# Splitting the last 512 output columns of the second token tile between VectorE, ScalarE and GpSimd, with separate stores

A Trainium2 kernel in raw Bass, reviewed for correctness before it was run.

## The reference

~~~python
import math
import jax, jax.numpy as jnp
from jax import lax
import numpy as np
D_MODEL = 1024
BATCH = 1
SEQ = 256
DEPTH = 1
HEAD_DIM = 64
FOX_HEADS = 8
MOBA_HEADS = 8
FOX_WIDTH = FOX_HEADS * HEAD_DIM
MOBA_WIDTH = MOBA_HEADS * HEAD_DIM
MIX_WIDTH = FOX_WIDTH + MOBA_WIDTH
IN_WIDTH = 4 * FOX_WIDTH + FOX_HEADS + 4 * MOBA_WIDTH
FOX_Q_BLOCK = 128
MOBA_BLOCK = 256
MOBA_TOPK = 3
MOBA_Q_CHUNK = 16
RMS_EPS = 1e-6
kernel_name = "hybrid_fox_moba_block"
def rms_norm(x, g):
    xf = x.astype(jnp.float32)
    y = xf * lax.rsqrt(jnp.mean(xf * xf, axis=-1, keepdims=True) + RMS_EPS)
    return (y * g.astype(jnp.float32)).astype(x.dtype)
def alibi_slopes(n_heads):
    return jnp.asarray(2.0 ** (-8.0 * np.arange(1, n_heads + 1) / n_heads), dtype=jnp.float32)
def split_heads(t, n_heads):
    b, s, _ = t.shape
    return t.reshape(b, s, n_heads, HEAD_DIM).transpose(0, 2, 1, 3)
def merge_heads(t):
    b, h, s, d = t.shape
    return t.transpose(0, 2, 1, 3).reshape(b, s, h * d)
def fox_attention(q, k, v, log_f):
    S = q.shape[2]
    F = jnp.cumsum(log_f, axis=-1)
    scale = HEAD_DIM ** -0.5
    outs = []
    for start in range(0, S, FOX_Q_BLOCK):
        end = start + FOX_Q_BLOCK
        qb = q[:, :, start:end]
        kb = k[:, :, :end]
        vb = v[:, :, :end]
        logits = jnp.einsum('bhtd,bhsd->bhts', qb, kb, preferred_element_type=jnp.float32) * scale
        logits = logits + F[:, :, start:end, None] - F[:, :, None, :end]
        t_pos = jnp.arange(start, end)[:, None]
        s_pos = jnp.arange(end)[None, :]
        logits = jnp.where(s_pos <= t_pos, logits, -jnp.inf)
        p = jax.nn.softmax(logits, axis=-1)
        outs.append(jnp.einsum('bhts,bhsd->bhtd', p.astype(v.dtype), vb))
    return jnp.concatenate(outs, axis=2)
def moba_attention(q, k, v, slopes):
    B, H, S, d = q.shape
    nb = -(-S // MOBA_BLOCK)
    pad = nb * MOBA_BLOCK - S
    kp = jnp.pad(k, ((0, 0), (0, 0), (0, pad), (0, 0)))
    vp = jnp.pad(v, ((0, 0), (0, 0), (0, pad), (0, 0)))
    kblk = kp.reshape(B, H, nb, MOBA_BLOCK, d)
    vblk = vp.reshape(B, H, nb, MOBA_BLOCK, d)
    kmean = jnp.mean(kblk.astype(jnp.float32), axis=3)
    n_sel = min(MOBA_TOPK, nb - 1)
    scale = HEAD_DIM ** -0.5
    n_chunks = S // MOBA_Q_CHUNK
    b_idx = jnp.arange(B)[:, None, None, None]
    h_idx = jnp.arange(H)[None, :, None, None]
    blk_ids = jnp.arange(nb)
    in_blk = jnp.arange(MOBA_BLOCK)
    def chunk_fn(c):
        start = c * MOBA_Q_CHUNK
        qc = lax.dynamic_slice_in_dim(q, start, MOBA_Q_CHUNK, axis=2)
        t_pos = start + jnp.arange(MOBA_Q_CHUNK)
        qblk = start // MOBA_BLOCK
        own_start = qblk * MOBA_BLOCK
        k_own = lax.dynamic_slice_in_dim(kp, own_start, MOBA_BLOCK, axis=2)
        v_own = lax.dynamic_slice_in_dim(vp, own_start, MOBA_BLOCK, axis=2)
        s_own = own_start + in_blk
        dist_own = (t_pos[:, None] - s_own[None, :]).astype(jnp.float32)
        lg_own = jnp.einsum('bhqd,bhkd->bhqk', qc, k_own, preferred_element_type=jnp.float32) * scale
        lg_own = lg_own - slopes[:, None, None] * dist_own
        lg_own = jnp.where(s_own[None, :] <= t_pos[:, None], lg_own, -jnp.inf)
        if n_sel == 0:
            p_own = jax.nn.softmax(lg_own, axis=-1)
            return jnp.einsum('bhqk,bhkd->bhqd', p_own.astype(v.dtype), v_own)
        gate = jnp.einsum('bhqd,bhnd->bhqn', qc.astype(jnp.float32), kmean)
        gate = jnp.where(blk_ids < qblk, gate, -jnp.inf)
        _, sel = lax.top_k(gate, n_sel)
        sel_valid = sel < qblk
        k_sel = kblk[b_idx, h_idx, sel]
        v_sel = vblk[b_idx, h_idx, sel]
        s_sel = sel[..., None] * MOBA_BLOCK + in_blk
        dist_sel = (t_pos[None, None, :, None, None] - s_sel).astype(jnp.float32)
        lg_sel = jnp.einsum('bhqd,bhqnkd->bhqnk', qc, k_sel, preferred_element_type=jnp.float32) * scale
        lg_sel = lg_sel - slopes[None, :, None, None, None] * dist_sel
        lg_sel = jnp.where(sel_valid[..., None], lg_sel, -jnp.inf)
        lg_sel = lg_sel.reshape(B, H, MOBA_Q_CHUNK, n_sel * MOBA_BLOCK)
        p = jax.nn.softmax(jnp.concatenate([lg_sel, lg_own], axis=-1), axis=-1).astype(v.dtype)
        p_sel = p[..., :n_sel * MOBA_BLOCK].reshape(B, H, MOBA_Q_CHUNK, n_sel, MOBA_BLOCK)
        p_own = p[..., n_sel * MOBA_BLOCK:]
        return (jnp.einsum('bhqnk,bhqnkd->bhqd', p_sel, v_sel)
                + jnp.einsum('bhqk,bhkd->bhqd', p_own, v_own))
    outs = lax.map(chunk_fn, jnp.arange(n_chunks))
    return outs.transpose(1, 2, 0, 3, 4).reshape(B, H, S, d)
def setup_inputs(seed: int = 0) -> dict:
    key = jax.random.key(seed)
    kx, k1, k2, k3, k4, k5 = jax.random.split(key, 6)
    x = jax.random.normal(kx, (BATCH, SEQ, D_MODEL), jnp.float32)
    norm_pre_g = 1.0 + 0.02 * jax.random.normal(k1, (DEPTH, D_MODEL), jnp.float32)
    w_in = jax.random.normal(k2, (DEPTH, D_MODEL, IN_WIDTH), jnp.float32) * D_MODEL ** -0.5
    fox_forget_b = jax.random.uniform(k3, (DEPTH, FOX_HEADS), jnp.float32, minval=1.0, maxval=5.0)
    w_out = jax.random.normal(k4, (DEPTH, MIX_WIDTH, D_MODEL), jnp.float32) * MIX_WIDTH ** -0.5
    norm_post_g = 1.0 + 0.02 * jax.random.normal(k5, (DEPTH, D_MODEL), jnp.float32)
    return {"x": x, "norm_pre_g": norm_pre_g, "w_in": w_in, "fox_forget_b": fox_forget_b,
            "w_out": w_out, "norm_post_g": norm_post_g}
def reference(x, norm_pre_g, w_in, fox_forget_b, w_out, norm_post_g):
    sizes = [FOX_WIDTH] * 4 + [FOX_HEADS] + [MOBA_WIDTH] * 4
    offsets = [int(o) for o in np.cumsum(sizes)[:-1]]
    slopes = alibi_slopes(MOBA_HEADS)
    for layer in range(DEPTH):
        h = rms_norm(x, norm_pre_g[layer])
        proj = jnp.einsum('bsd,de->bse', h, w_in[layer])
        q_a, k_a, v_a, g_a, f_a, q_b, k_b, v_b, g_b = jnp.split(proj, offsets, axis=-1)
        log_f = jax.nn.log_sigmoid((f_a + fox_forget_b[layer]).astype(jnp.float32))
        y_a = fox_attention(split_heads(q_a, FOX_HEADS), split_heads(k_a, FOX_HEADS),
                            split_heads(v_a, FOX_HEADS), log_f.transpose(0, 2, 1))
        y_a = merge_heads(y_a) * jax.nn.silu(g_a)
        y_b = moba_attention(split_heads(q_b, MOBA_HEADS), split_heads(k_b, MOBA_HEADS),
                             split_heads(v_b, MOBA_HEADS), slopes)
        y_b = merge_heads(y_b) * jax.nn.silu(g_b)
        y = jnp.einsum('bse,ed->bsd', jnp.concatenate([y_a, y_b], axis=-1), w_out[layer])
        x = x + rms_norm(y, norm_post_g[layer])
    return x
_drawn_inputs = setup_inputs
def setup_inputs(seed=0):
    import zlib
    import numpy as np
    out = dict(_drawn_inputs(seed))
    spreads = {}
    factors = {}
    for name, (base, spread) in spreads.items():
        noise = np.random.default_rng([zlib.crc32(name.encode()), seed]).standard_normal(out[name].shape)
        drawn = base * np.exp(spread * noise) if base else spread * noise
        out[name] = __import__('jax').numpy.asarray(drawn.astype(out[name].dtype))
    for name, factor in factors.items():
        out[name] = (out[name] * factor).astype(out[name].dtype)
    return out
~~~

## The kernel before

This version passed the check below.

Parts that the change does not touch are left out, as marked.

~~~python
from contextlib import ExitStack
import concourse.bass as bass
from concourse import mybir
F32 = mybir.dt.float32
F32R = mybir.dt.float32r
ALU = mybir.AluOpType
ACT = mybir.ActivationFunctionType
P = 128
SEQ = 256
D_MODEL = 1024
HEAD_DIM = 64
HEADS = 8
KT = D_MODEL // P
TT = SEQ // P
PAIRS = 2 * HEADS // 2
FOX_PAIRS = HEADS // 2
HALF = D_MODEL // 2
UNIT = 1024
V_UNITS = PAIRS * P * D_MODEL // (P * UNIT)
G_UNITS, QK_UNITS = PAIRS, 2 * PAIRS
UNITS = V_UNITS + G_UNITS + QK_UNITS
QK_0 = V_UNITS + G_UNITS
RING = 4
OUT_OWN = 4
EPS = 1e-6
SCALE = HEAD_DIM ** -0.5
MASKED = -1e32
PARTS = ("hi", "lo")
X_LOADS = 4
WARM_UP = 8
N_CONST = 4
PASSES = ((0, 0), (0, 1), (1, 0))
NB = P + SEQ
def hybrid_layer(nc, xt, x, g_pre, w_units, w_f, f_bias, w_out, g_post, out):
    ctx = ExitStack()
    def sb(name, shape, dt=F32):
        return ctx.enter_context(nc.sbuf_tensor(name, shape, dt))
    def sem(name):
        return ctx.enter_context(nc.semaphore(name))
    with ctx:
# ... lines 41 to 45 left out
        gpre_col = sb("gpre_col", [P, KT])
        gpost_row = sb("gpost_row", [P, D_MODEL])
        wf = sb("wf", [P, KT, HEADS])
        fb_col = sb("fb_col", [HEADS, 1])
# ... lines 50 to 52 left out
        wo = [sb(f"wo_{n}", [P, OUT_OWN, D_MODEL], F32R) for n in PARTS]
        v = sb("v", [P, 2 * TT, D_MODEL], F32R)
        v_pair = sb("v_pair", [P, 2, 2 * TT, P], F32R)
        q_hi = sb("q_hi", [P, 2, SEQ], F32R)
        q_lo = sb("q_lo", [P, 2, SEQ], F32R)
# ... lines 58 to 70 left out
        rrow = sb("rrow", [P, SEQ])
        ms = sb("ms", [P, TT])
        root = sb("root", [P, TT])
        rstd = sb("rstd", [P, TT])
        newton = sb("newton", [P, 2, TT])
        neg_max = sb("neg_max", [P, 4])
        row_sum = sb("row_sum", [P, 4])
        row_inv = sb("row_inv", [P, 4])
        out_sq = sb("out_sq", [P, 5])
        y = xg
        diag = bias[:, 0, 0:SEQ].rearrange("p (t n) -> p t n", t=TT)
        decay = squares
        x_nat = x_t[:, :, :].rearrange("p a b -> p (a b)").rearrange("p (t d) -> p t d", t=TT)
        fz = logits[0:HEADS, :, :].rearrange("p a n -> p (a n)").rearrange("p (a n) -> p a n", n=SEQ)
        ones_row = probs[0:HEADS, 0, 0:SEQ]
        f_neg = probs[0:HEADS, 1, 0:SEQ]
        junk = squares[:, :, :].rearrange("p a b -> p (a b)").rearrange("p (t d) -> p t d", t=TT)
        y_post = h32[:, :, :].rearrange("p a b -> p (a b)").rearrange("p (t d) -> p t d", t=TT)
        decay_dram = nc.dram_tensor("decay_rows_scratch", (HEADS, SEQ), F32, kind="Internal").ap()
        bank = [ctx.enter_context(nc.psum_tensor(f"bank{b}", [P, HALF], F32)) for b in range(8)]
# ... lines 91 to 96 left out
        pv_ps = bank[6][:, :].rearrange("p (a n) -> p a n", a=2)
        out_groups = [(0, slice(0, HALF), bank[7][:, :]), (0, slice(HALF, D_MODEL), bank[0][:, :]),
                      (1, slice(0, HALF), bank[1][:, :]), (1, slice(HALF, HALF + SEQ), bank[2][:, 0:SEQ]),
                      (1, slice(HALF + SEQ, D_MODEL), bank[3][:, 0:SEQ])]
        head_rows = [slice(0, HEAD_DIM), slice(HEAD_DIM, P)]
        s_g_in, s_wf_in, s_fb_in = sem("g_pre_in"), sem("w_f_in"), sem("f_bias_in")
        s_x_in = [sem(f"x_in{c}") for c in range(X_LOADS)]
# ... lines 104 to 116 left out
        s_wfg, s_f = sem("wfg_ready"), sem("f_ready")
        s_sq, s_sqsum, s_ssq = sem("squares_done"), sem("square_sums"), sem("ssq_ready")
        s_ms, s_root, s_rstd = sem("mean_square"), sem("root_ready"), sem("rstd_ready")
        s_diag, s_rbc, s_rrow = sem("diag_ready"), sem("rstd_broadcast"), sem("rrow_ready")
        s_fabs, s_fexp, s_fln = sem("f_abs"), sem("f_exp"), sem("f_ln")
        s_decay, s_decay_st, s_decay_in = sem("decay_rows"), sem("decay_stored"), sem("decay_in")
        s_h32, s_hhi, s_hlo = sem("h32_ready"), sem("h_hi"), sem("h_lo")
        s_vhi, s_vlo = sem("v_hi"), sem("v_lo")
        s_gmul, s_gate = sem("gate_products"), sem("gates_ready")
        s_qhi, s_qlo = sem("q_hi"), sem("q_lo")
        s_khi, s_klo = sem("k_hi"), sem("k_lo")
        s_qk = sem("scores_ready")
        s_bias = sem("bias_ready")
        s_logits = sem("logits_ready")
        s_exp = sem("exp_done")
        s_inv, s_norm = sem("row_inv_ready"), sem("probs_normed")
        s_pt = sem("probs_transposed")
        s_pthi, s_ptlo = sem("pt_hi"), sem("pt_lo")
        s_pv = sem("pv_ready")
        s_y, s_yhi, s_ylo = sem("y_ready"), sem("y_hi"), sem("y_lo")
        s_group = sem("out_group")
        s_osq, s_oms, s_oroot = sem("out_squares"), sem("out_mean_square"), sem("out_root")
        s_ypost, s_yscaled = sem("y_post_ready"), sem("y_post_scaled")
        s_fin = [[sem(f"fin_ready{t}{c}") for c in range(2)] for t in range(TT)]
        s_stored = sem("stored")
        block = ctx.enter_context(nc.Block())
        @block.sync
        def _(sp):
            n = KT // X_LOADS
            sp.dma_start(gpre_col[:, :], g_pre).then_inc(s_g_in, 16)
            for c in range(X_LOADS):
                sp.dma_start(x_t[:, n * c:n * c + n, :], xt[:, n * c:n * c + n, :]).then_inc(s_x_in[c], 16)
                if c == 0:
                    sp.dma_start(wf[:, :, :], w_f).then_inc(s_wf_in, 16)
                    sp.dma_start(raw[:, c, 0:HALF], w_units[c, :, 0:HALF]).then_inc(s_raw_half, 16)
                if c == 0:
                    sp.dma_start(raw[:, c, HALF:], w_units[c, :, HALF:]).then_inc(s_raw_in[c], 16)
                else:
                    sp.dma_start(raw[:, c, :], w_units[c]).then_inc(s_raw_in[c], 16)
            sp.dma_start(fb_col[:, :], f_bias).then_inc(s_fb_in, 16)
            def load_unit(r, s):
                sp.wait_ge(s_lo, r * RING + s + 1 - RING)
                sp.dma_start(raw[:, s, :], w_units[r * RING + s]).then_inc(s_raw_in[s], 16)
            for s in range(RING):
                load_unit(1, s)
            for u in range(V_UNITS, QK_0 + RING):
                load_unit(u // RING, u % RING)
                j = (u - V_UNITS - 3) // 2
                if u % 2 and 0 <= j < OUT_OWN:
                    if j > 1:
                        sp.wait_ge(s_olo, j - 1)
                    sp.dma_start(raw_out[:, j % 2, :], w_out[j]).then_inc(s_raw_out_in[j % 2], 16)
            sp.dma_start(gpost_row[:, :], g_post[0:1, :].to_broadcast((P, D_MODEL))).then_inc(s_gpost_in, 16)
            for s in range(RING):
                load_unit(QK_0 // RING + 1, s)
            sp.wait_ge(s_vlo, 2 * TT)
            for i in range(1, PAIRS + 1):
                if i > 2:
                    sp.wait_ge(s_pv, i - 2)
                sp.dma_start(v_pair[:, (i - 1) % 2, :, :].bitcast(F32),
                             v[:, :, (i - 1) * P:i * P].bitcast(F32)).then_inc(s_vpair_in[(i - 1) % 2], 16)
                for u in range(QK_0 + 6 + 2 * i, QK_0 + 8 + 2 * i):
                    if u < UNITS:
                        load_unit(u // RING, u % RING)
                    elif u < UNITS + RING:
                        sp.wait_ge(s_lo, u + 1 - RING)
                        sp.dma_start(raw[:, u % RING, :], w_out[OUT_OWN + u - UNITS]).then_inc(s_raw_in[u % RING], 16)
            sp.wait_ge(s_h32, KT)
            sp.dma_start(x_nat, x).then_inc(s_xnat_in, 16)
            for t, c in ((0, 0), (0, 1), (1, 0)):
                sp.wait_ge(s_fin[t][c], 1)
                sp.dma_start(out[t, :, c * HALF:(c + 1) * HALF],
                             x_nat[:, t, c * HALF:(c + 1) * HALF]).then_inc(s_stored, 16)
            sp.wait_ge(s_stored, 16 * 2 * TT)
        @block.gpsimd
        def _(pool):
            done = [0]
            def link(ins):
                done[0] += 1
                ins.then_inc(s_pool, 1)
                pool.wait_ge(s_pool, done[0])
            pool.memset(ones[:, :], 1.0).then_inc(s_ones, 1)
            link(pool.memset(ident[:, :], 0.0))
            pool.affine_select(out=ident[:, :], in_=ident[:, :], compare_op=ALU.not_equal, fill=1.0,
                               base=0, pattern=[[-1, P]], channel_multiplier=1).then_inc(s_const, 1)
            for part in k_wide:
                pool.memset(part[:, :, :].bitcast(F32), 0.0).then_inc(s_const, 1)
            pool.memset(ones_row, 1.0).then_inc(s_const, 1)
            pool.memset(causal[:, :], 0.0).then_inc(s_pool, 1)
            pool.iota(dist[:, 0:P], pattern=[[1, P]], base=0, channel_multiplier=-1,
                      allow_small_or_imprecise_dtypes=True).then_inc(s_pool, 1)
            pool.iota(dist[:, P:NB], pattern=[[1, SEQ]], base=-P, channel_multiplier=-1,
                      allow_small_or_imprecise_dtypes=True).then_inc(s_pool, 1)
            for n in range(HEADS):
                pool.memset(slope_col[:, n:n + 1], 2.0 ** (-8.0 * (n + 1) / HEADS) / SCALE).then_inc(s_pool, 1)
            done[0] += 3 + HEADS
            pool.wait_ge(s_pool, done[0])
            for m in (causal, dist):
# ... lines 215 to 219 left out
            for c in range(1, X_LOADS):
                pool.wait_ge(s_sq, c + 1)
                link(pool.tensor_tensor(squares[:, 0:n, :], squares[:, 0:n, :], squares[:, n * c:n * c + n, :], ALU.add))
            pool.tensor_tensor(squares[:, 0, :], squares[:, 0, :], squares[:, 1, :], ALU.add).then_inc(s_sqsum, 1)
            def fox_bias(i):
                for lo, hi in ((0, P), (P, NB)):
                    last = pool.tensor_tensor(bias[:, :, lo:hi], decay[:, bass.ds(2 * i, 2), 0:hi - lo],
                                              causal[:, lo:hi].unsqueeze(1).to_broadcast((P, 2, hi - lo)), ALU.add)
                    if lo == 0:
                        last.then_inc(s_bias, 1)
                last.then_inc(s_bias, 1)
            def moba_bias(i):
                for lo, hi in ((0, P), (P, NB)):
                    pool.tensor_tensor(bias[:, :, lo:hi],
                                       dist[:, lo:hi].unsqueeze(1).to_broadcast((P, 2, hi - lo)),
                                       slope_col[:, bass.ds(2 * i - HEADS, 2)].unsqueeze(2).to_broadcast((P, 2, hi - lo)),
                                       ALU.mult).then_inc(s_bias, 1)
            def norm_probs(i):
                pool.wait_ge(s_inv, i + 1)
                for t, (lo, hi) in enumerate(((0, P), (P, NB))):
                    pool.tensor_tensor(probs[:, :, lo:hi], probs[:, :, lo:hi],
                                       row_inv[:, t::2].unsqueeze(2).to_broadcast((P, 2, hi - lo)),
                                       ALU.mult).then_inc(s_norm, 1)
            def y_low(i):
                pool.wait_ge(s_yhi, i + 1)
# ... lines 245 to 255 left out
            out_unit_low(OUT_OWN - 1)
            pool.wait_ge(s_logits, 4)
            norm_probs(0)
            fox_bias(1)
            with pool.Fori(2, FOX_PAIRS) as i:
                norm_probs(i - 1)
                pool.wait_ge(s_logits, 4 * i)
                fox_bias(i)
                y_low(i - 2)
            with pool.Fori(FOX_PAIRS, PAIRS) as i:
                norm_probs(i - 1)
                pool.wait_ge(s_logits, 4 * i)
                moba_bias(i)
                y_low(i - 2)
            norm_probs(PAIRS - 1)
            y_low(PAIRS - 2)
            y_low(PAIRS - 1)
            pool.wait_ge(s_xnat_in, 16)
            pool.wait_ge(s_ypost, 2)
            pool.wait_ge(s_rstd, 2)
            pool.tensor_tensor(y_post[:, 0, HALF:], y_post[:, 0, HALF:], rstd[:, 0:1].to_broadcast((P, HALF)),
                               ALU.mult).then_inc(s_yscaled, 1)
            pool.wait_ge(s_yscaled, 1)
            pool.tensor_tensor(x_nat[:, 0, HALF:], x_nat[:, 0, HALF:], y_post[:, 0, HALF:], ALU.add).then_inc(s_fin[0][1], 1)
        @block.scalar
        def _(act):
            def unit_high(s, n, used=None):
                act.wait_ge(s_raw_in[s], n)
                if used is not None:
                    act.wait_ge(s_used, used)
                nc.scalar.activation(w[0][:, s, :], raw[:, s, :], ACT.Copy).then_inc(s_hi, 1)
            def out_unit_high(j):
                act.wait_ge(s_raw_out_in[j % 2], 16 * (j // 2 + 1))
                nc.scalar.activation(wo[0][:, j, :], raw_out[:, j % 2, :], ACT.Copy).then_inc(s_ohi, 1)
            act.wait_ge(s_ones, 1)
            nc.scalar.activation(root[:, 0:1], ones[:, 0:1], ACT.Copy).then_inc(s_table, 1)
            act.wait_ge(s_g_in, 16)
            n = KT // X_LOADS
            def square(c):
                nc.scalar.activation(squares[:, n * c:n * c + n, :], x_t[:, n * c:n * c + n, :],
                                     ACT.Square).then_inc(s_sq, 1)
            for c in range(X_LOADS):
                act.wait_ge(s_x_in[c], 16)
                for j in range(n * c, n * c + n):
                    nc.scalar.activation(xg[0][:, j, :], x_t[:, j, :], ACT.Copy,
                                         scale=gpre_col[:, j:j + 1]).then_inc(s_xghi, 1)
                if c == 0:
                    act.wait_ge(s_raw_half, 16)
                    nc.scalar.activation(w[0][:, 0, 0:HALF], raw[:, 0, 0:HALF], ACT.Copy).then_inc(s_half_hi, 1)
                    act.wait_ge(s_raw_in[0], 16)
                    nc.scalar.activation(w[0][:, 0, HALF:], raw[:, 0, HALF:], ACT.Copy).then_inc(s_hi, 1)
                else:
                    unit_high(c, 16)
                    square(c - 1)
# ... lines 310 to 316 left out
            def value_high(c):
                act.wait_ge(s_used, 4 * c + 4)
                act.wait_ge(s_rstd, 1)
                for t in range(TT):
                    nc.scalar.activation(v[:, t, c * HALF:(c + 1) * HALF], v_banks[c][t][:, :], ACT.Copy,
                                         scale=rstd[:, t:t + 1]).then_inc(s_vhi, 1)
            unit_high(3, 32, 4)
            value_high(0)
            unit_high(0, 48, 5)
            act.wait_ge(s_fabs, 1)
            nc.scalar.activation(fz[:, 1, :], fz[:, 1, :], ACT.Exp, scale=-1.0).then_inc(s_fexp, 1)
            act.wait_ge(s_fexp, 1)
            nc.scalar.activation(fz[:, 2, :], fz[:, 1, :], ACT.Ln, bias=1.0).then_inc(s_fln, 1)
            unit_high(1, 48, 6)
            value_high(1)
            def gate_round(r):
                for s in range(RING):
# ... lines 334 to 337 left out
                    if r > V_UNITS // RING and s % 2 == 0:
                        part = slice(s // 2 * KT // 2, (s // 2 + 1) * KT // 2)
                        act.wait_ge(s_h32, (s // 2 + 1) * KT // 2)
                        nc.scalar.activation(h[0][:, part, :], h32[:, part, :], ACT.Copy).then_inc(s_hhi, 1)
                    if s % 2:
                        out_unit_high(r * 2 - V_UNITS // 2 + s // 2)
# ... lines 344 to 347 left out
            def probs_high(i):
                act.wait_ge(s_pt, i + 1)
                nc.scalar.activation(p_t0[0][:, :, :], pt0_ps, ACT.Copy).then_inc(s_pthi, 1)
                nc.scalar.activation(p_t1[0][:, :, :], pt1_ps, ACT.Copy).then_inc(s_pthi, 1)
            def exps(i):
                for a in range(2):
                    act.wait_ge(s_logits, 4 * i + 2 * a + 2)
                    for t, (lo, hi) in enumerate(((0, P), (P, NB))):
                        c = 2 * a + t
                        nc.scalar.activation(probs[:, a, lo:hi], logits[:, a, lo:hi], ACT.Exp,
                                             bias=neg_max[:, c:c + 1], scale=-1.0,
                                             accum_out=row_sum[:, c:c + 1]).then_inc(s_exp, 1)
            def y_high(i):
                act.wait_ge(s_y, 2 * i + 2)
                nc.scalar.activation(y[0][:, bass.ds(i, 1), :], y32[:, :].unsqueeze(1), ACT.Copy).then_inc(s_yhi, 1)
            def query_high(i, b):
                act.wait_ge(s_used, QK_0 + 1 + 2 * i)
                nc.scalar.activation(q_hi[:, b, :], bank[0][:, 0:SEQ], ACT.Copy).then_inc(s_qhi, 1)
            def key_high(i):
                act.wait_ge(s_used, QK_0 + 2 + 2 * i)
                for a, own in enumerate(head_rows):
                    nc.scalar.activation(k_wide[0][own, a, :], bank[1][own, 0:SEQ], ACT.Copy).then_inc(s_khi, 1)
            def gates_silu():
                act.wait_ge(s_gmul, PAIRS)
# ... lines 372 to 388 left out
            act.wait_ge(s_const, N_CONST)
            attend(0, 0, 16 * (QK_0 // RING + 1), first=1)
            attend(1, 1, 16 * (QK_0 // RING + 2), first=2)
            attend(2, 0, 16 * (QK_0 // RING + 2), fresh=True)
            attend(3, 1, 16 * (QK_0 // RING + 3))
            with act.Fori(2, PAIRS // 2) as it:
                for b in range(2):
                    attend(2 * it + b, b, 16 * (it + QK_0 // RING + 1 + b))
            unit_high(2, 16 * (UNITS // RING + 1), UNITS - 1)
            y_high(PAIRS - 3)
            probs_high(PAIRS - 2)
            unit_high(3, 16 * (UNITS // RING + 1), UNITS)
            exps(PAIRS - 1)
            y_high(PAIRS - 2)
            probs_high(PAIRS - 1)
            y_high(PAIRS - 1)
            nc.scalar.activation(junk[:, 0, 0:1], rstd[:, 0:1], ACT.Sqrt).then_inc(s_table, 1)
            act.wait_ge(s_table, 2)
            for n, (t, cols, group) in enumerate(out_groups):
                act.wait_ge(s_group, n + 1)
                nc.scalar.activation(junk[:, t, cols], group, ACT.Square, accum_out=out_sq[:, n:n + 1]).then_inc(s_osq, 1)
                if cols.stop == D_MODEL:
                    act.wait_ge(s_oms, t + 1)
                    nc.scalar.activation(root[:, t:t + 1], ms[:, t:t + 1], ACT.Sqrt).then_inc(s_oroot, 1)
            act.wait_ge(s_fin[TT - 1][1], 1)
            act.dma_start(out[TT - 1, :, HALF:], x_nat[:, TT - 1, HALF:]).then_inc(s_stored, 16)
        @block.vector
        def _(dve):
            done = [0]
            def link(ins):
                done[0] += 1
                ins.then_inc(s_dve, 1)
                dve.wait_ge(s_dve, done[0])
            def unit_low(s, count):
                dve.wait_ge(s_hi, count)
                nc.vector.tensor_tensor(w[1][:, s, :], raw[:, s, :], w[0][:, s, :].bitcast(F32),
                                        ALU.subtract).then_inc(s_lo, 1)
            dve.wait_ge(s_g_in, 16)
            dve.wait_ge(s_wf_in, 16)
            nc.vector.tensor_tensor(wf[:, :, :], wf[:, :, :],
                                    gpre_col[:, :].unsqueeze(2).to_broadcast((P, KT, HEADS)), ALU.mult).then_inc(s_wfg, 1)
            for j in range(KT):
                if j == KT // X_LOADS:
                    dve.wait_ge(s_half_hi, 1)
                    nc.vector.tensor_tensor(w[1][:, 0, 0:HALF], raw[:, 0, 0:HALF], w[0][:, 0, 0:HALF].bitcast(F32),
                                            ALU.subtract).then_inc(s_half_lo, 1)
                    dve.wait_ge(s_hi, 1)
                    nc.vector.tensor_tensor(w[1][:, 0, HALF:], raw[:, 0, HALF:], w[0][:, 0, HALF:].bitcast(F32),
                                            ALU.subtract).then_inc(s_lo, 1)
                elif j and j % (KT // X_LOADS) == 0:
                    unit_low(j // (KT // X_LOADS) - 1, j // (KT // X_LOADS))
                dve.wait_ge(s_xghi, j + 1)
                nc.vector.scalar_tensor_tensor(out=xg[1][:, j, :], in0=x_t[:, j, :], scalar=gpre_col[:, j:j + 1],
                                               in1=xg[0][:, j, :].bitcast(F32), op0=ALU.mult,
                                               op1=ALU.subtract).then_inc(s_xglo, 1)
            for u in range(X_LOADS - 1, 7):
                unit_low(u % RING, u + 1)
            dve.wait_ge(s_ssq, 1)
            nc.vector.tensor_scalar(ms[:, :], ssq_ps[:, 0:TT], 1.0 / D_MODEL, EPS, ALU.mult, ALU.add).then_inc(s_ms, 1)
            dve.wait_ge(s_root, 1)
            inv, step = newton[:, 0, :], newton[:, 1, :]
            link(nc.vector.reciprocal(inv, root[:, :]))
            link(nc.vector.tensor_tensor(step, inv, inv, ALU.mult))
            link(nc.vector.tensor_tensor(step, step, ms[:, :], ALU.mult))
            link(nc.vector.tensor_scalar(step, step, -0.5, 1.5, ALU.mult, ALU.add))
            nc.vector.tensor_tensor(rstd[:, :], inv, step, ALU.mult).then_inc(s_rstd, 1)
            dve.wait_ge(s_rstd, 1)
            dve.wait_ge(s_const, N_CONST)
            for t in range(TT):
                nc.vector.tensor_scalar(diag[:, t, :], ident[:, :], rstd[:, t:t + 1], None, ALU.mult).then_inc(s_diag, 1)
            unit_low(3, 8)
            def value_low(c):
                for t in range(TT):
                    dve.wait_ge(s_vhi, 2 * c + t + 1)
                    cols = slice(c * HALF, (c + 1) * HALF)
                    nc.vector.scalar_tensor_tensor(out=v[:, TT + t, cols], in0=v_banks[c][t][:, :],
                                                   scalar=rstd[:, t:t + 1], in1=v[:, t, cols].bitcast(F32),
                                                   op0=ALU.mult, op1=ALU.subtract).then_inc(s_vlo, 1)
            dve.wait_ge(s_rbc, 1)
            nc.vector.tensor_copy(rrow[:, :], rrow_ps[:, 0:SEQ]).then_inc(s_rrow, 1)
            dve.wait_ge(s_rrow, 1)
            dve.wait_ge(s_f, 1)
            dve.wait_ge(s_fb_in, 16)
            link(nc.vector.tensor_tensor(fz[:, 0, :], f_ps[0:HEADS, 0:SEQ], rrow[0:HEADS, :], ALU.mult))
            link(nc.vector.tensor_scalar(fz[:, 0, :], fz[:, 0, :], fb_col[:, :], None, ALU.add))
            link(nc.vector.tensor_scalar(fz[:, 1, :], fz[:, 0, :], -1.0, None, ALU.mult))
            nc.vector.tensor_tensor(fz[:, 1, :], fz[:, 1, :], fz[:, 0, :], ALU.max).then_inc(s_fabs, 1)
            link(nc.vector.tensor_scalar(f_neg, fz[:, 0, :], 0.0, 1.0 / SCALE, ALU.min, ALU.mult))
            unit_low(0, 9)
            value_low(0)
            unit_low(1, 10)
            dve.wait_ge(s_fln, 1)
            link(nc.vector.scalar_tensor_tensor(out=fz[:, 1, :], in0=fz[:, 2, :], scalar=1.0 / SCALE, in1=f_neg,
                                                op0=ALU.mult, op1=ALU.subtract))
            nc.vector.tensor_tensor_scan(fz[:, 0, :], ones_row, fz[:, 1, :], 0.0, ALU.mult, ALU.add).then_inc(s_decay, 1)
            value_low(1)
            def gate_round(r):
                for s in range(RING):
# ... lines 487 to 489 left out
                    nc.vector.tensor_tensor(gate[:, u - V_UNITS, :], bank[s % 2][:, 0:SEQ], rrow[:, :],
                                            ALU.mult).then_inc(s_gmul, 1)
                    if r == V_UNITS // RING:
                        for j in (2 * s, 2 * s + 1):
                            nc.vector.scalar_tensor_tensor(out=h32[:, j, :], in0=x_t[:, j, :],
                                                           scalar=gpre_col[:, j:j + 1], in1=rrow[:, :],
                                                           op0=ALU.mult, op1=ALU.mult).then_inc(s_h32, 1)
                    if r > V_UNITS // RING and s % 2 == 0:
                        dve.wait_ge(s_hhi, s // 2 + 1)
                        part = slice(s // 2 * KT // 2, (s // 2 + 1) * KT // 2)
                        nc.vector.tensor_tensor(h[1][:, part, :], h32[:, part, :], h[0][:, part, :].bitcast(F32),
                                                ALU.subtract).then_inc(s_hlo, 1)
# ... lines 502 to 513 left out
            def row_logits(i, a):
                for t, (lo, hi, ps) in enumerate(((0, P, s0_ps), (P, NB, s1_ps))):
                    c = 2 * a + t
                    nc.vector.tensor_tensor_reduce(out=logits[:, a, lo:hi], in0=ps[:, a, :], in1=bias[:, a, lo:hi],
                                                   scale=-SCALE, scalar=3.0e38, op0=ALU.add, op1=ALU.min,
                                                   accum_out=neg_max[:, c:c + 1]).then_inc(s_logits, 1)
            def row_inverses(i):
# ... lines 521 to 531 left out
            def gated(i):
                dve.wait_ge(s_pv, i + 1)
                for a in range(2):
                    rows = slice(a * HEAD_DIM, (a + 1) * HEAD_DIM)
                    nc.vector.tensor_tensor(y32[rows, :].unsqueeze(1), pv_ps[rows, a:a + 1, :],
                                            gate[rows, bass.ds(i, 1), :], ALU.mult).then_inc(s_y, 1)
            def attend(i, b, first=0):
                unit_low((2 * b + 2) % RING, QK_0 + 3 + 2 * i)
# ... lines 540 to 560 left out
            attend(0, 0, first=1)
            attend(1, 1, first=2)
            dve.wait_ge(s_gate, 1)
            attend(2, 0)
            attend(3, 1)
            with dve.Fori(2, PAIRS // 2) as it:
                for b in range(2):
                    attend(2 * it + b, b)
            unit_low(2, UNITS + 3)
            probs_low(PAIRS - 2, PAIRS - 1)
            row_logits(PAIRS - 1, 0)
            row_logits(PAIRS - 1, 1)
            unit_low(3, UNITS + 4)
            row_inverses(PAIRS - 1)
            dve.wait_ge(s_ylo, PAIRS - 2)
            gated(PAIRS - 2)
            probs_low(PAIRS - 1)
            dve.wait_ge(s_ylo, PAIRS - 1)
            gated(PAIRS - 1)
            dve.wait_ge(s_gpost_in, 16)
            dve.wait_ge(s_xnat_in, 16)
            def times_g(n):
                t, cols, group = out_groups[n]
                dve.wait_ge(s_osq, n + 1)
                nc.vector.tensor_tensor(y_post[:, t, cols], group, gpost_row[:, cols], ALU.mult).then_inc(s_ypost, 1)
            def out_rstd(t, groups):
                r, a, m = newton[:, 0, t:t + 1], newton[:, 1, t:t + 1], ms[:, t:t + 1]
                for n in groups:
                    dve.wait_ge(s_osq, n + 1)
                    if n == groups[0]:
                        ins = nc.vector.tensor_scalar(m, out_sq[:, n:n + 1], 1.0 / D_MODEL, EPS, ALU.mult, ALU.add)
                    else:
                        ins = nc.vector.scalar_tensor_tensor(out=m, in0=out_sq[:, n:n + 1], scalar=1.0 / D_MODEL,
                                                             in1=m, op0=ALU.mult, op1=ALU.add)
                    if n != groups[-1]:
                        link(ins)
                ins.then_inc(s_oms, 1)
                times_g(groups[-1])
                dve.wait_ge(s_oms, t + 1)
                link(nc.vector.tensor_scalar(a, m, -0.5, None, ALU.mult))
                dve.wait_ge(s_oroot, t + 1)
                link(nc.vector.reciprocal(r, root[:, t:t + 1]))
                link(nc.vector.scalar_tensor_tensor(out=a, in0=r, scalar=a, in1=r, op0=ALU.mult, op1=ALU.mult))
                nc.vector.scalar_tensor_tensor(out=rstd[:, t:t + 1], in0=a, scalar=1.5, in1=r, op0=ALU.add,
                                               op1=ALU.mult).then_inc(s_rstd, 1)
                dve.wait_ge(s_rstd, t + 2)
            def residual(t, c, groups):
                dve.wait_ge(s_ypost, groups)
                cols = slice(c * HALF, (c + 1) * HALF)
                nc.vector.scalar_tensor_tensor(out=x_nat[:, t, cols], in0=y_post[:, t, cols], scalar=rstd[:, t:t + 1],
                                               in1=x_nat[:, t, cols], op0=ALU.mult, op1=ALU.add).then_inc(s_fin[t][c], 1)
            times_g(0)
            out_rstd(0, (0, 1))
            times_g(2)
            residual(0, 0, 1)
            times_g(3)
            out_rstd(1, (2, 3, 4))
            residual(1, 0, 3)
            residual(1, 1, 5)
        @block.tensor
        def _(pe):
            def products(dst, stationary, moving, count):
                n = 0
                for j in range(count):
                    for a, b in PASSES:
                        n += 1
                        last = nc.tensor.matmul(dst, stationary(a, j), moving(b, j), start=n == 1,
                                                stop=n == count * len(PASSES))
                return last
            def value_half(u, n):
                c, m = divmod(u, V_UNITS // 2)
                j = 2 * m + n
                if u == 0 and n == 0:
                    pe.wait_ge(s_half_lo, 1)
                else:
                    pe.wait_ge(s_lo, u + 1)
                if c == 0:
                    pe.wait_ge(s_xglo, j + 1)
                for a, b in PASSES:
                    for t in range(TT):
                        last = nc.tensor.matmul(v_banks[c][t][:, :], xg[a][:, j, t * P:(t + 1) * P],
                                                w[b][:, u % RING, n * HALF:(n + 1) * HALF],
                                                start=j == 0 and (a, b) == PASSES[0],
                                                stop=j == KT - 1 and (a, b) == PASSES[-1])
# ... lines 645 to 666 left out
            pe.wait_ge(s_sqsum, 1)
            for t in range(TT):
                last = nc.tensor.matmul(ssq_ps[:, t:t + 1], squares[:, 0, t * P:(t + 1) * P], ones[:, 0:1],
                                        start=True, stop=True)
            last.then_inc(s_ssq, 1)
            for u in range(4, 6):
                value_unit(u)
            pe.wait_ge(s_diag, TT)
            for t in range(TT):
                last = nc.tensor.matmul(rrow_ps[:, t * P:(t + 1) * P], ones[:, :], diag[:, t, :], start=True, stop=True)
            last.then_inc(s_rbc, 1)
# ... lines 678 to 695 left out
            def scores(i, b):
# ... lines 697 to 699 left out
                pe.wait_ge(s_klo, 2 * i + 2)
                for dst, rows, keys in ((s0_ps, slice(0, P), P), (s1_ps, slice(P, SEQ), SEQ)):
                    nc.tensor.matmul(dst, q_hi[:, b, rows], k_wide[0][:, :, 0:keys], start=True, stop=False)
                    nc.tensor.matmul(dst, q_hi[:, b, rows], k_wide[1][:, :, 0:keys], start=False, stop=False)
# ... lines 704 to 712 left out
            def values(i, b, loads):
# ... lines 714 to 716 left out
                for n, (t, (x, z)) in enumerate(order):
                    dst = pv_ps if t == 0 else pv_ps[:, :, P:SEQ]
                    last = nc.tensor.matmul(dst, v_pair[:, b, x * TT + t, :], (p_t0, p_t1)[t][z][:, :, :],
                                            start=n == 0, stop=n == len(order) - 1)
                last.then_inc(s_pv, 1)
            def query(i, b):
# ... lines 723 to 753 left out
            def out_part(g, pairs):
                t, cols, dst = out_groups[g]
                for p in pairs:
                    for a, b in PASSES:
                        wide = wo[b][:, p, cols] if p < OUT_OWN else w[b][:, p - OUT_OWN, cols]
                        last = nc.tensor.matmul(dst, y[a][:, p, t * P:(t + 1) * P], wide,
                                                start=p == 0 and (a, b) == PASSES[0],
# ... lines 761 to 788 left out
def kernel(**inputs):
# ... lines 790 to 793 left out
    w_in = np.asarray(inputs["w_in"])[0]
    group = HEADS * HEAD_DIM
    names = ["qa", "ka", "va", "ga", "fa", "qb", "kb", "vb", "gb"]
    widths = [group] * 4 + [HEADS] + [group] * 4
    starts = np.cumsum([0] + widths)
    cols = {n: w_in[:, s:s + width] for n, s, width in zip(names, starts, widths)}
# ... lines 800 to 821 left out
    aps = {n: nc.dram_tensor("in_" + n, a.shape, mybir.dt.from_np(a.dtype), kind="ExternalInput").ap()
           for n, a in arrays.items()}
    aps["out"] = nc.dram_tensor("out_0", (TT, P, D_MODEL), F32, kind="ExternalOutput").ap()
# ... lines 825 to 828 left out
~~~

## The change

The change shortens the serial tail of the layer. Columns 512:768 of the second tile stay in PSUM: VectorE multiplies them by the post-norm gain in place, then adds the residual straight from the bank. Columns 768:1024 are scaled by `rstd` on ScalarE and added to the residual on GpSimd while VectorE finishes the rest. Each quarter gets its own store, and the final count on `s_stored` grows to match.

~~~diff
--- before.py
+++ after.py
@@ -137,8 +137,9 @@
         s_group = sem("out_group")
         s_osq, s_oms, s_oroot = sem("out_squares"), sem("out_mean_square"), sem("out_root")
         s_ypost, s_yscaled = sem("y_post_ready"), sem("y_post_scaled")
         s_fin = [[sem(f"fin_ready{t}{c}") for c in range(2)] for t in range(TT)]
+        s_last = sem("fin_last_columns")
         s_stored = sem("stored")
         block = ctx.enter_context(nc.Block())
         @block.sync
         def _(sp):
@@ -186,9 +187,11 @@
             for t, c in ((0, 0), (0, 1), (1, 0)):
                 sp.wait_ge(s_fin[t][c], 1)
                 sp.dma_start(out[t, :, c * HALF:(c + 1) * HALF],
                              x_nat[:, t, c * HALF:(c + 1) * HALF]).then_inc(s_stored, 16)
-            sp.wait_ge(s_stored, 16 * 2 * TT)
+            sp.wait_ge(s_last, 1)
+            sp.dma_start(out[1, :, HALF + SEQ:], x_nat[:, 1, HALF + SEQ:]).then_inc(s_stored, 16)
+            sp.wait_ge(s_stored, 16 * (2 * TT + 1))
         @block.gpsimd
         def _(pool):
             done = [0]
             def link(ins):
@@ -276,8 +279,11 @@
             pool.tensor_tensor(y_post[:, 0, HALF:], y_post[:, 0, HALF:], rstd[:, 0:1].to_broadcast((P, HALF)),
                                ALU.mult).then_inc(s_yscaled, 1)
             pool.wait_ge(s_yscaled, 1)
             pool.tensor_tensor(x_nat[:, 0, HALF:], x_nat[:, 0, HALF:], y_post[:, 0, HALF:], ALU.add).then_inc(s_fin[0][1], 1)
+            pool.wait_ge(s_yscaled, 2)
+            pool.tensor_tensor(x_nat[:, 1, HALF + SEQ:], x_nat[:, 1, HALF + SEQ:], y_post[:, 1, HALF + SEQ:],
+                               ALU.add).then_inc(s_last, 1)
         @block.scalar
         def _(act):
             def unit_high(s, n, used=None):
                 act.wait_ge(s_raw_in[s], n)
@@ -409,10 +415,14 @@
                 nc.scalar.activation(junk[:, t, cols], group, ACT.Square, accum_out=out_sq[:, n:n + 1]).then_inc(s_osq, 1)
                 if cols.stop == D_MODEL:
                     act.wait_ge(s_oms, t + 1)
                     nc.scalar.activation(root[:, t:t + 1], ms[:, t:t + 1], ACT.Sqrt).then_inc(s_oroot, 1)
-            act.wait_ge(s_fin[TT - 1][1], 1)
-            act.dma_start(out[TT - 1, :, HALF:], x_nat[:, TT - 1, HALF:]).then_inc(s_stored, 16)
+            act.wait_ge(s_ypost, len(out_groups))
+            act.wait_ge(s_rstd, TT + 1)
+            nc.scalar.activation(y_post[:, 1, HALF + SEQ:], y_post[:, 1, HALF + SEQ:], ACT.Copy,
+                                 scale=rstd[:, 1:2]).then_inc(s_yscaled, 1)
+            act.wait_ge(s_fin[1][1], 1)
+            act.dma_start(out[1, :, HALF:HALF + SEQ], x_nat[:, 1, HALF:HALF + SEQ]).then_inc(s_stored, 16)
         @block.vector
         def _(dve):
             done = [0]
             def link(ins):
@@ -581,9 +591,10 @@
             dve.wait_ge(s_xnat_in, 16)
             def times_g(n):
                 t, cols, group = out_groups[n]
                 dve.wait_ge(s_osq, n + 1)
-                nc.vector.tensor_tensor(y_post[:, t, cols], group, gpost_row[:, cols], ALU.mult).then_inc(s_ypost, 1)
+                kept = group if n == 3 else y_post[:, t, cols]
+                nc.vector.tensor_tensor(kept, group, gpost_row[:, cols], ALU.mult).then_inc(s_ypost, 1)
             def out_rstd(t, groups):
                 r, a, m = newton[:, 0, t:t + 1], newton[:, 1, t:t + 1], ms[:, t:t + 1]
                 for n in groups:
                     dve.wait_ge(s_osq, n + 1)
@@ -605,19 +616,20 @@
                                                op1=ALU.mult).then_inc(s_rstd, 1)
                 dve.wait_ge(s_rstd, t + 2)
             def residual(t, c, groups):
                 dve.wait_ge(s_ypost, groups)
-                cols = slice(c * HALF, (c + 1) * HALF)
-                nc.vector.scalar_tensor_tensor(out=x_nat[:, t, cols], in0=y_post[:, t, cols], scalar=rstd[:, t:t + 1],
+                cols = out_groups[groups - 1][1]
+                kept = out_groups[3][2] if groups == 4 else y_post[:, t, cols]
+                nc.vector.scalar_tensor_tensor(out=x_nat[:, t, cols], in0=kept, scalar=rstd[:, t:t + 1],
                                                in1=x_nat[:, t, cols], op0=ALU.mult, op1=ALU.add).then_inc(s_fin[t][c], 1)
             times_g(0)
             out_rstd(0, (0, 1))
             times_g(2)
             residual(0, 0, 1)
             times_g(3)
             out_rstd(1, (2, 3, 4))
             residual(1, 0, 3)
-            residual(1, 1, 5)
+            residual(1, 1, 4)
         @block.tensor
         def _(pe):
             def products(dst, stationary, moving, count):
                 n = 0
~~~

## The check

The check is the build for the chip, then a run in the instruction-level simulator with its race detector on. The run must end, and the outputs must be finite and agree with the reference within bounds. The ways it can end:

A. it passes
B. a data race: two accesses to the same memory (SBUF, PSUM or DRAM) that nothing orders, a PSUM bank conflict among them
C. a semaphore race: a wait that different increments can meet, or an increment or clear that is not ordered with a wait and can change what the wait sees
D. deadlock or hang: instructions wait on each other for ever, whether the build finds the cycle, the simulator stops, or the run times out
E. NaN or inf turns up in an output or on the way
F. wrong values: finite, but they differ from the reference by more than the check allows
G. a read of memory that was never written or still holds another tile's data, or an access out of bounds
H. the build refuses the kernel: no space, an operand or instruction that the hardware rules do not allow, or a check of the builder such as low-precision accumulation
I. the chip stops the program with an error

## The review, before the run

Order of risk: the shared semaphore `s_yscaled`, then the in-place PSUM product, then the store counts.

**`s_yscaled` (least trusted).** Before the change only GpSimd raised it. GpSimd did its `y_post[:, 0, HALF:]` product with `.then_inc(s_yscaled, 1)`, then `pool.wait_ge(s_yscaled, 1)`, then the add that reads that product. Now ScalarE also raises it, from `nc.scalar.activation(y_post[:, 1, HALF + SEQ:], ..., scale=rstd[:, 1:2]).then_inc(s_yscaled, 1)`.

The question is whether ScalarE's increment is ordered after GpSimd's own increment, or after GpSimd's first wait.
- ScalarE's gates are `act.wait_ge(s_ypost, len(out_groups))` (5) and `act.wait_ge(s_rstd, TT + 1)` (3). Only VectorE raises either one.
- In `times_g`, `out_rstd` and `residual`, on the way to `s_ypost` = 5 and `s_rstd` = 3, VectorE waits on `s_osq`, `s_oroot` and its own `s_dve`, `s_oms`, `s_rstd` and `s_ypost`. It waits on nothing that GpSimd does in this tail.
- GpSimd's product is gated by `s_xnat_in`, `s_ypost` 2 and `s_rstd` 2. If it is late, for example behind `y_low`, nothing holds ScalarE back.

So the two increments are concurrent, and `wait_ge(s_yscaled, 1)` can be met by either. If ScalarE's comes first, the value is 1 while the product over `y_post[:, 0, HALF:]` is still in flight. The next add may then read unscaled values.

By likely timing GpSimd wins. Its product can start after the first `out_rstd`, while ScalarE's scaling waits for two more gain products, a residual and the whole second `out_rstd`. That is duration, not order, and a race detector judges order.

The second wait, `wait_ge(s_yscaled, 2)`, needs both increments and is sound. A separate semaphore for ScalarE's scaling would have closed the hole.

**Bank 2 in place.** `times_g(3)` waits `s_osq` 4, so ScalarE's Square of that group, and the matmuls before it, are done. Group 4 lives in bank 3, so neither PE nor ScalarE touches bank 2 afterwards. `residual(1, 1, 4)` waits `s_ypost` 4, which is exactly `times_g(3)`: the calls run 0, 1, 2, 3, 4. Each VectorE instruction has one PSUM tensor input, and the output is fp32. Safe.

**Column selection.** `out_groups[groups - 1][1]` gives 0:512 for `groups` 1 and 3, and 512:768 for 4. All match their `t`. Safe.

**Columns 768:1024.** VectorE writes `y_post` (`s_ypost` 5) and ScalarE scales it after `s_rstd` 3. GpSimd adds after `s_yscaled` 2 and SP stores after `s_last` 1. `x_nat` is loaded under `s_xnat_in`, on which GpSimd already waited. Other writers of `x_nat` use disjoint columns. Safe.

**`s_stored`.** SP issues 3 + 1 stores and ScalarE one: 5 × 16 = 80 = `16 * (2 * TT + 1)`. Two queues feed it, but its only wait is for the whole sum, so it is not ambiguous.

**Deadlock.** ScalarE issues the last Square and Sqrt before its new waits, so VectorE can finish `out_rstd(1, ...)`. GpSimd's new wait sits after its other work. No cycle.

**Numerics and build.** The arithmetic is the same product and sum in fp32. The ScalarE table page of the Trainium skill says cheap functions such as copy are in every set, so Copy after Sqrt is fine. One extra semaphore is no concern.

Chances: A 15%, B 7%, C 73%, D 1%, E 1%, F 1%, G 1%, H 1%, I 0%.

Forecast: C

## The result

The version failed with a semaphore race.

~~~text
SemaphoreRace: Activation (I-653) increments semaphore 178:y_post_scaled from 1 to 2 and is not ordered after Pool (I-310)'s wait for it >= 1, which can be met by Pool (I-308) (incremented it to 1) and also by this update: on hardware the wait may pass after either.
~~~

## The repair

A later version passed the same check. Against the failing version:

~~~diff
--- before.py
+++ after.py
@@ -132,19 +132,19 @@
         s_inv, s_norm = sem("row_inv_ready"), sem("probs_normed")
         s_pt = sem("probs_transposed")
         s_pthi, s_ptlo = sem("pt_hi"), sem("pt_lo")
         s_pv = sem("pv_ready")
         s_y, s_yhi, s_ylo = sem("y_ready"), sem("y_hi"), sem("y_lo")
         s_group = sem("out_group")
         s_osq, s_oms, s_oroot = sem("out_squares"), sem("out_mean_square"), sem("out_root")
         s_ypost, s_yscaled = sem("y_post_ready"), sem("y_post_scaled")
         s_fin = [[sem(f"fin_ready{t}{c}") for c in range(2)] for t in range(TT)]
-        s_last = sem("fin_last_columns")
+        s_yscaled_last, s_last = sem("last_columns_scaled"), sem("fin_last_columns")
         s_stored = sem("stored")
         block = ctx.enter_context(nc.Block())
         @block.sync
         def _(sp):
             n = KT // X_LOADS
             sp.dma_start(gpre_col[:, :], g_pre).then_inc(s_g_in, 16)
             for c in range(X_LOADS):
                 sp.dma_start(x_t[:, n * c:n * c + n, :], xt[:, n * c:n * c + n, :]).then_inc(s_x_in[c], 16)
                 if c == 0:
@@ -274,19 +274,19 @@
             y_low(PAIRS - 2)
             y_low(PAIRS - 1)
             pool.wait_ge(s_xnat_in, 16)
             pool.wait_ge(s_ypost, 2)
             pool.wait_ge(s_rstd, 2)
             pool.tensor_tensor(y_post[:, 0, HALF:], y_post[:, 0, HALF:], rstd[:, 0:1].to_broadcast((P, HALF)),
                                ALU.mult).then_inc(s_yscaled, 1)
             pool.wait_ge(s_yscaled, 1)
             pool.tensor_tensor(x_nat[:, 0, HALF:], x_nat[:, 0, HALF:], y_post[:, 0, HALF:], ALU.add).then_inc(s_fin[0][1], 1)
-            pool.wait_ge(s_yscaled, 2)
+            pool.wait_ge(s_yscaled_last, 1)
             pool.tensor_tensor(x_nat[:, 1, HALF + SEQ:], x_nat[:, 1, HALF + SEQ:], y_post[:, 1, HALF + SEQ:],
                                ALU.add).then_inc(s_last, 1)
         @block.scalar
         def _(act):
             def unit_high(s, n, used=None):
                 act.wait_ge(s_raw_in[s], n)
                 if used is not None:
                     act.wait_ge(s_used, used)
                 nc.scalar.activation(w[0][:, s, :], raw[:, s, :], ACT.Copy).then_inc(s_hi, 1)
@@ -413,19 +413,19 @@
             for n, (t, cols, group) in enumerate(out_groups):
                 act.wait_ge(s_group, n + 1)
                 nc.scalar.activation(junk[:, t, cols], group, ACT.Square, accum_out=out_sq[:, n:n + 1]).then_inc(s_osq, 1)
                 if cols.stop == D_MODEL:
                     act.wait_ge(s_oms, t + 1)
                     nc.scalar.activation(root[:, t:t + 1], ms[:, t:t + 1], ACT.Sqrt).then_inc(s_oroot, 1)
             act.wait_ge(s_ypost, len(out_groups))
             act.wait_ge(s_rstd, TT + 1)
             nc.scalar.activation(y_post[:, 1, HALF + SEQ:], y_post[:, 1, HALF + SEQ:], ACT.Copy,
-                                 scale=rstd[:, 1:2]).then_inc(s_yscaled, 1)
+                                 scale=rstd[:, 1:2]).then_inc(s_yscaled_last, 1)
             act.wait_ge(s_fin[1][1], 1)
             act.dma_start(out[1, :, HALF:HALF + SEQ], x_nat[:, 1, HALF:HALF + SEQ]).then_inc(s_stored, 16)
         @block.vector
         def _(dve):
             done = [0]
             def link(ins):
                 done[0] += 1
                 ins.then_inc(s_dve, 1)
                 dve.wait_ge(s_dve, done[0])
~~~

## Which parts matter

Each of these was run through the same check:

- only the part of the repair at lines 141 to 141 (from `s_last = sem("fin_last_columns")`) of the failing version: failed with a semaphore race, as before
- the repair without its part at lines 283 to 283 (from `pool.wait_ge(s_yscaled, 2)`) of the failing version: deadlocked ("DeadlockException: Deadlock detected! / simulate(): machine quiescent with 6 timeline(s) still parked — deadlock: /   core 0 I-159: parked on SemWait { wait: SyncWait { sync_type: semaphore, id: 184, ant_name: Some("fin_last_columns"), wait_mode: sem_ge_imm, wait_value: Some(1), wait_reg: None }, receive_overhead_ns: 0 }")
- the repair without its part at lines 422 to 422 (from `scale=rstd[:, 1:2]).then_inc(s_yscaled, 1)`) of the failing version: failed with a semaphore race, as before

## Why

The fault is one semaphore, `s_yscaled`, raised by two engines that nothing orders against each other.

- GpSimd raises it once, from the product on `y_post[:, 0, HALF:]` that ends `ALU.mult).then_inc(s_yscaled, 1)`. It then runs `pool.wait_ge(s_yscaled, 1)` before the add that reads that product.
- The change adds a second increment on ScalarE, `scale=rstd[:, 1:2]).then_inc(s_yscaled, 1)`, and a second GpSimd wait, `pool.wait_ge(s_yscaled, 2)`.

ScalarE's scaling is gated by `act.wait_ge(s_ypost, len(out_groups))` and `act.wait_ge(s_rstd, TT + 1)`, that is 5 and 3. VectorE alone raises those two. In the tail, `times_g`, `out_rstd` and `residual` wait on `s_osq`, `s_oroot`, `s_oms`, `s_rstd`, `s_ypost` and `s_dve`. None of these is raised by GpSimd's product or by any GpSimd instruction after it. So the printed code shows no chain of waits from GpSimd's wait for 1 to ScalarE's increment.

The message states this directly. In the simulated run Pool (I-308) took the semaphore to 1 and Activation (I-653) took it from 1 to 2, so the increments came in the intended order. The checker objects because I-653 "is not ordered after" Pool (I-310)'s wait for `>= 1`. Either increment could have made the value 1. The later wait for 2 is not ambiguous, because the total is exactly 2 and both increments are needed.

The repair declares `s_yscaled_last`, has ScalarE raise it, and has GpSimd wait for it with `pool.wait_ge(s_yscaled_last, 1)`. Each of these two semaphores then has one increment and one wait value, so each wait can only mean the event it names. This is a cure and not a silencing, because no order is assumed that the code does not enforce.

The runs of parts show how the three edits divide the work:

- The declaration alone changes nothing, and the same race is reported.
- Without the ScalarE edit, `s_yscaled` still has two sources and the race is reported as before. GpSimd would also wait on a semaphore that nobody raises, but the race is what the run reports.
- Without the GpSimd edit, the run deadlocks and the race is not what is reported. ScalarE now raises `s_yscaled_last`, so `s_yscaled` stops at 1. GpSimd's `pool.wait_ge(s_yscaled, 2)` stands just before the add that raises `s_last`, and that add never runs. The sync engine's `sp.wait_ge(s_last, 1)` then parks, which is the printed wait on `fin_last_columns`. This is a missing increment, not a circle of waits.

So moving the ScalarE increment removes the race, and the GpSimd edit keeps the wait matched to it. The in-place product in bank 2, the choice of columns in `residual`, the split stores and the count `16 * (2 * TT + 1)` stand unchanged in the version that passed. They have nothing to do with the fault.

The repair is one way out. Making ScalarE wait for an increment that GpSimd raises after its first wait, such as `s_fin[0][1]`, should also order the two, at the cost of a wait that may stall ScalarE (not run). The evidence does not show how close the two increments come in time. Only one of the six parked timelines of the deadlock is printed.

## On a chip

Harm is possible but not shown: if ScalarE's increment came first, GpSimd's wait for 1 would pass before the product on `y_post[:, 0, HALF:]` was known to be complete. The GPSIMD Engine Reference of the Trainium skill says consecutive Pool instructions are no barrier between cores and describes stale reads across cores, but here each core reads the partitions it wrote itself, so a stale read is not established. By the code ScalarE's increment also comes after the second `out_rstd`, so the early pass would need a late GpSimd.

## The review in hindsight

The review named the cause and chose the right letter. The deciding step was listing what gates ScalarE's increment and asking whether any of it depends on GpSimd: "It waits on nothing that GpSimd does in this tail." It also kept duration apart from order, and the message bears this out, since the simulated order was the intended one. Its remark that a separate semaphore would close the hole matches the repair.

Two details were looser than the rest. "If it is late, for example behind `y_low`" is a weak example: `out_part` multiplies `y[a][:, p, ...]`, and the pass (1, 0) uses the low part that `y_low` produces, so the groups ScalarE squares should already depend on it. The gap lies at the product itself.

"The next add may then read unscaled values" was stated without checking that the product and the add use the same partitions on the same GpSimd cores.

## What to carry to other kernels

When a change makes a second engine raise an existing semaphore, look at every wait below the new total and ask whether each increment that the wait is not meant to count is ordered after that wait, or after the increments that it is meant to count. Likely timing does not count: here the run reached the values in the intended order and was still refused. Giving the new event its own semaphore closed the hole here, but the increment and its wait must move together. In the runs above, moving only the increment deadlocked, and moving only the wait left the race.
